# A change to a kernel

A Trainium2 kernel in Tile for eight cores. Each change is traced through the code before it is run; then its result is given, and at the end why.

## The reference

~~~python
import math
import jax, jax.numpy as jnp
from jax import lax
import numpy as np
D_MODEL = 1024
BATCH = 1
SEQ = 1024
DEPTH = 2
N_MIXERS = 2
N_POOL_LAYERS = (DEPTH + 1) // 2
N_MLSTM_LAYERS = DEPTH // 2
POOL_WINDOWS = (2, 4, 8, 16)
N_POOL_GROUPS = len(POOL_WINDOWS)
POOL_GROUP_DIM = D_MODEL // N_POOL_GROUPS
N_HEADS = 4
DV = D_MODEL // N_HEADS
DQK = DV // 2
CHUNK = 64
QK_W = N_HEADS * DQK
V_W = N_HEADS * DV
MLSTM_IN_W = 2 * QK_W + 2 * V_W + 2 * N_HEADS
D_FF = int(math.ceil(8 * D_MODEL / 3 / 256) * 256)
EPS = 1e-6
kernel_name = "hybrid_pool_mlstm_swiglu_trunk"
def rms_norm(x, g):
    xf = x.astype(jnp.float32)
    y = xf * lax.rsqrt(jnp.mean(xf * xf, axis=-1, keepdims=True) + EPS)
    return y.astype(x.dtype) * g
def pool_mixer(x, w, scale):
    B, S, D = x.shape
    xg = x.reshape(B, S, N_POOL_GROUPS, POOL_GROUP_DIM).astype(jnp.float32)
    cs = jnp.cumsum(xg, axis=1)
    pos = jnp.arange(1, S + 1, dtype=jnp.float32)
    outs = []
    for g, win in enumerate(POOL_WINDOWS):
        c = cs[:, :, g]
        prev = jnp.pad(c[:, :S - win], ((0, 0), (win, 0), (0, 0)))
        cnt = jnp.minimum(pos, float(win))[None, :, None]
        outs.append((c - prev) / cnt)
    pooled = jnp.stack(outs, axis=2) - xg
    y = jnp.einsum('bsgc,gcd->bsgd', pooled.astype(x.dtype), w).reshape(B, S, D)
    return y * scale
def mlstm_chunkwise(q, k, v, i_pre, logf):
    B, H, S, _ = q.shape
    nc = S // CHUNK
    def to_chunks(a):
        a = a.reshape(a.shape[:2] + (nc, CHUNK) + a.shape[3:])
        return jnp.moveaxis(a, 2, 0)
    xs = (to_chunks(q), to_chunks(k), to_chunks(v), to_chunks(i_pre), to_chunks(logf))
    causal = jnp.tril(jnp.ones((CHUNK, CHUNK), dtype=bool))
    def step(carry, inp):
        C, n, m = carry
        qc, kc, vc, ic, fc = inp
        b = jnp.cumsum(fc, axis=-1)
        log_d = b[..., :, None] - b[..., None, :] + ic[..., None, :]
        log_d = jnp.where(causal, log_d, -jnp.inf)
        log_inter = b + m[..., None]
        m_t = jnp.maximum(log_inter, jnp.max(log_d, axis=-1))
        d = jnp.exp(log_d - m_t[..., None])
        inter = jnp.exp(log_inter - m_t)
        s = jnp.einsum('bhtk,bhsk->bhts', qc, kc) * d
        num = inter[..., None] * jnp.einsum('bhtk,bhkv->bhtv', qc, C) \
            + jnp.einsum('bhts,bhsv->bhtv', s, vc)
        den = inter * jnp.einsum('bhtk,bhk->bht', qc, n) + jnp.sum(s, axis=-1)
        h = num / jnp.maximum(jnp.abs(den), jnp.exp(-m_t))[..., None]
        m_new = m_t[..., -1]
        decay = jnp.exp(b[..., -1] + m - m_new)
        w = jnp.exp(b[..., -1:] - b + ic - m_new[..., None])
        kw = kc * w[..., None]
        C_new = decay[..., None, None] * C + jnp.einsum('bhsk,bhsv->bhkv', kw, vc)
        n_new = decay[..., None] * n + jnp.sum(kw, axis=2)
        return (C_new, n_new, m_new), h
    init = (jnp.zeros((B, H, DQK, DV), jnp.float32),
            jnp.zeros((B, H, DQK), jnp.float32),
            jnp.zeros((B, H), jnp.float32))
    _, hs = lax.scan(step, init, xs)
    return jnp.moveaxis(hs, 0, 2).reshape(B, H, S, DV)
def mlstm_mixer(x, w_in, gate_bias, head_norm, w_out):
    B, S, _ = x.shape
    proj = x @ w_in
    q, k, v, o, gates = jnp.split(proj, [QK_W, 2 * QK_W, 2 * QK_W + V_W, 2 * QK_W + 2 * V_W], axis=-1)
    gates = gates.astype(jnp.float32) + gate_bias.astype(jnp.float32)
    i_pre = jnp.transpose(gates[..., :N_HEADS], (0, 2, 1))
    logf = jax.nn.log_sigmoid(jnp.transpose(gates[..., N_HEADS:], (0, 2, 1)))
    def heads(a, d):
        return jnp.transpose(a.reshape(B, S, N_HEADS, d), (0, 2, 1, 3)).astype(jnp.float32)
    qh = heads(q, DQK) * (DQK ** -0.5)
    kh = heads(k, DQK)
    vh = heads(v, DV)
    h = mlstm_chunkwise(qh, kh, vh, i_pre, logf)
    h = jnp.transpose(h, (0, 2, 1, 3))
    h = h * lax.rsqrt(jnp.mean(h * h, axis=-1, keepdims=True) + EPS)
    h = h.reshape(B, S, V_W).astype(x.dtype) * head_norm
    h = h * jax.nn.sigmoid(o)
    return h @ w_out
def swiglu(x, w_in, w_out):
    gu = x @ w_in
    g, u = gu[..., :D_FF], gu[..., D_FF:]
    return (jax.nn.silu(g) * u) @ w_out
def setup_float32(seed: int = 0) -> dict:
    key = jax.random.key(0)
    ks = jax.random.split(key, 16)
    f32 = jnp.float32
    nrm = lambda k, shape, s: jax.random.normal(k, shape, f32) * s
    fgate_bias = jnp.linspace(3.0, 6.0, N_HEADS, dtype=f32)
    gate_bias = jnp.concatenate([
        nrm(ks[6], (N_MLSTM_LAYERS, N_HEADS), 0.1),
        fgate_bias[None, :] + nrm(ks[7], (N_MLSTM_LAYERS, N_HEADS), 0.1)], axis=-1)
    return {
        "x": nrm(ks[0], (BATCH, SEQ, D_MODEL), 1.0),
        "pool_norm": 1.0 + nrm(ks[1], (N_POOL_LAYERS, D_MODEL), 0.02),
        "pool_w": nrm(ks[2], (N_POOL_LAYERS, N_POOL_GROUPS, POOL_GROUP_DIM, POOL_GROUP_DIM), POOL_GROUP_DIM ** -0.5),
        "pool_scale": 0.5 + nrm(ks[3], (N_POOL_LAYERS, D_MODEL), 0.05),
        "mlstm_norm": 1.0 + nrm(ks[4], (N_MLSTM_LAYERS, D_MODEL), 0.02),
        "mlstm_w_in": nrm(ks[5], (N_MLSTM_LAYERS, D_MODEL, MLSTM_IN_W), D_MODEL ** -0.5),
        "mlstm_gate_bias": gate_bias,
        "mlstm_head_norm": 1.0 + nrm(ks[8], (N_MLSTM_LAYERS, V_W), 0.02),
        "mlstm_w_out": nrm(ks[9], (N_MLSTM_LAYERS, V_W, D_MODEL), V_W ** -0.5),
        "ffn_norm": 1.0 + nrm(ks[10], (DEPTH, D_MODEL), 0.02),
        "ffn_w_in": nrm(ks[11], (DEPTH, D_MODEL, 2 * D_FF), D_MODEL ** -0.5),
        "ffn_w_out": nrm(ks[12], (DEPTH, D_FF, D_MODEL), D_FF ** -0.5),
        "final_norm": 1.0 + nrm(ks[13], (D_MODEL,), 0.02),
    }
def reference_float32(x, pool_norm, pool_w, pool_scale, mlstm_norm, mlstm_w_in, mlstm_gate_bias,
              mlstm_head_norm, mlstm_w_out, ffn_norm, ffn_w_in, ffn_w_out, final_norm):
    h = x
    for i in range(DEPTH):
        j = i // N_MIXERS
        if i % N_MIXERS == 0:
            h = h + pool_mixer(rms_norm(h, pool_norm[j]), pool_w[j], pool_scale[j])
        else:
            h = h + mlstm_mixer(rms_norm(h, mlstm_norm[j]), mlstm_w_in[j], mlstm_gate_bias[j],
                                mlstm_head_norm[j], mlstm_w_out[j])
        h = h + swiglu(rms_norm(h, ffn_norm[i]), ffn_w_in[i], ffn_w_out[i])
    return rms_norm(h, final_norm)
_drawn_inputs = setup_float32
def setup_float32(seed=0):
    import zlib
    import numpy as np
    out = dict(_drawn_inputs(seed))
    spreads = {}
    factors = {'pool_norm': 4.416, 'mlstm_norm': 3.206, 'mlstm_head_norm': 6.903, 'final_norm': 2.741}
    for name, (base, spread) in spreads.items():
        noise = np.random.default_rng([zlib.crc32(name.encode()), seed]).standard_normal(out[name].shape)
        drawn = base * np.exp(spread * noise) if base else spread * noise
        out[name] = __import__('jax').numpy.asarray(drawn.astype(out[name].dtype))
    for name, factor in factors.items():
        out[name] = (out[name] * factor).astype(out[name].dtype)
    return out
def setup_inputs():
    return {k: jnp.asarray(v).astype(jnp.bfloat16) for k, v in setup_float32(0).items()}
def reference(**inputs):
    out = reference_float32(**{k: v.astype(jnp.float32) for k, v in inputs.items()})
    return jax.tree.map(lambda v: v.astype(jnp.bfloat16), out)
~~~

## The kernel

This version passes the check below. Parts that the changes do not touch are left out, as marked.

~~~python
import numpy as np
import ml_dtypes
import concourse.bass as bass
from concourse import mybir
from concourse.libnrt import (
    PhysicalAddress,
    get_dma_mask_from_physical,
    logical_to_physical_core_id,
)
F32 = mybir.dt.float32
BF16 = mybir.dt.bfloat16
ACTF = mybir.ActivationFunctionType
# ... lines 13 to 15 left out
D = 1024
KB = 8
T = 256
DFF = 2816
FH = DFF // 2
NF = FH // 128
# ... lines 22 to 33 left out
def _band_tables():
    band = np.zeros((4, 128, 4, 144), np.float32)
    band1 = np.zeros((128, 4, 128), np.float32)
# ... lines 37 to 66 left out
def kernel(tc, ins, outs):
# ... lines 68 to 71 left out
    pr = pid // 2
# ... lines 73 to 80 left out
    band1_d = nc.inline_tensor(band1_np.astype(bft).reshape(128, 4 * 128), name="bandd")
# ... lines 82 to 86 left out
    with ExitStack() as es:
        es.enter_context(tc.manual_schedule(engines={mybir.EngineType.PE, mybir.EngineType.Activation, mybir.EngineType.DVE}))
        const = es.enter_context(tc.tile_pool(name="const", bufs=1))
        wpool = es.enter_context(tc.tile_pool(name="wts", bufs=1))
        act_p = es.enter_context(tc.tile_pool(name="acts", bufs=1))
        work = es.enter_context(tc.tile_pool(name="work", bufs=3))
        ps = es.enter_context(tc.tile_pool(name="psum", bufs=1, space=bass.MemoryType.PSUM))
        def bank(dt=F32):
            return ps.tile([128, 512 if dt == F32 else 1024], dt, name="bank", tag="bank", bufs=8)
        SYNC = mybir.DependencyInfo(mybir.DependencyClass.Sync, mybir.DependencyReason.DATA)
        x = ins["x"]
        identb = const.tile([128, 128], BF16, name="identb")
        xh = act_p.tile([16, D], BF16, name="xh", tag="vt")
        xb = act_p.tile([128, 2, D], BF16, name="xb", tag="og")
        band = act_p.tile([128, 4, 144], BF16, name="band", tag="gT")
        band1 = act_p.tile([128, 4, 128], BF16, name="band1", tag="kw")
# ... lines 103 to 126 stand in the diff
            depth = depth_now[0]
            inst = nc.sync.dma_start(dst, src)
            if len(loads) >= depth:
                tc.add_manual_dep(inst.ins, loads[-depth].ins.name, SYNC, reason="few loads in flight")
            loads.append(inst)
        w_in = ins["ffn_w_in"]
        w_out = ins["ffn_w_out"]
# ... lines 134 to 154 left out
        wm = ins["mlstm_w_in"]
        wgt = wpool.tile([128, KB, 4], BF16, name="wgt")
        tabs = const.tile([128, 3, 128], F32, name="tabs")
        tri, maskbig, identf = tabs[:, 0, :], tabs[:, 1, :], tabs[:, 2, :]
        gb = const.tile([128, 4], BF16, name="gb")
        coef = const.tile([128, 16], F32, name="coef")
        gfin = const.tile([128, D], BF16, name="gfin")
        def cols(off, n):
            return wm[0, :, bass.ds(off, n)].rearrange("(kb p) n -> p kb n", p=128)
        def small_loads():
            nc.sync.dma_start(tabs[:], tab_d[:, :].rearrange("p (a t) -> p a t", a=3))
            nc.sync.dma_start(gb[:, 0:2], ins["mlstm_gate_bias"][0, bass.ds(par * 2, 2)].partition_broadcast(128))
# ... lines 167 to 173 stand in the diff
        wv, wog = wvo[:, :, 0:512], wvo[:, :, 512:1024]
        wmo = wpool.tile([128, 4, D], BF16, name="wmo")
        nc.sync.dma_start(wgt[:, :, 0:2], cols(par * 2 + 3072, 2))
        nc.sync.dma_start(wgt[:, :, 2:4], cols(par * 2 + 3076, 2))
        for kh in range(2):
            ks = slice(kh * 4, kh * 4 + 4)
# ... lines 180 to 182 left out
        for kh in range(2):
            ks = slice(kh * 4, kh * 4 + 4)
# ... lines 185 to 195 left out
        ssq = const.tile([128, 4], F32, name="ssq")
# ... lines 197 to 199 left out
        lneps = const.tile([128, 1], F32, name="lneps")
        nc.vector.memset(lneps[:], float(np.log(EPS)))
        ones_d = const.tile([128, 128], BF16, name="ones_d")
        nc.vector.memset(ones_d[:], 1.0 / D)
        ones_h = const.tile([128, 128], BF16, name="ones_h")
        nc.vector.memset(ones_h[:], 1.0 / 256)
        onesf = const.tile([128, 128], F32, name="onesf")
        nc.vector.memset(onesf[:], 1.0)
        zer = const.tile([128, 128], F32, name="zer")
        nc.vector.memset(zer[:], 0.0)
        def keep_warm(n):
# ... lines 211 to 217 stand in the diff
        rs = const.tile([128, 4], F32, name="rs")
        def ssq_split(src, np_, c):
            nc.scalar.activation(junk[0][0:np_, :], src[:, 0:512], ACTF.Square, accum_out=ssq[0:np_, c : c + 1])
            nc.vector.scalar_tensor_tensor(
                junk[1][0:np_, :], src[:, 512:D], 1.0, src[:, 512:D], op0=ALU.mult, op1=ALU.mult, accum_out=ssv[0:np_, c : c + 1]
            )
        def rstd_small(dst, src):
            nc.scalar.activation(dst, src, ACTF.Ln, scale=1.0 / D, bias=epsb[:])
            nc.scalar.activation(dst, dst, ACTF.Exp, scale=-0.5)
        def transposes(b):
            xp = bank(BF16)
# ... lines 229 to 277 stand in the diff
            nc.scalar.activation(sq, src, ACTF.Square)
            return sq
        def norm_mm(sqp, sqs, n0, n1):
            n = n1 - n0
            for jj in range(n):
                nc.tensor.matmul(sqp, lhsT=ones_d[:], rhs=sqs[:, jj, :], start=n0 + jj == 0, stop=n0 + jj == KB - 1)
        def rstd(sqp, n):
            rb = work.tile([128, n], F32, name="rb", tag=f"rb{n}", bufs=2)
            nc.scalar.activation(rb[:], sqp, ACTF.Ln, bias=epsb[:])
            nc.scalar.activation(rb[:], rb[:], ACTF.Exp, scale=-0.5)
            return rb
        def scale_h(xn, gv, rb, hs):
            for j in range(KB):
# ... lines 291 to 318 stand in the diff
                norm_mm(sqp[:, 0:128], r[dq], dq * 4, dq * 4 + 4)
            rb = rstd(sqp[:, 0:128], 128)
            scale_h(xn, gv, rb, HS[hf])
        xn0 = act_p.tile([128, KB, T], BF16, name="xn0", tag="xn")
        a0 = act_p.tile([128, NF, T], BF16, name="a0", tag="ffa")
        fblk = [(c, i) for c, (b0, nb) in enumerate(CHUNKS) for i in range(nb)]
        def ffn0_mm(gus, fs, hs, by_k):
            order = [(f, half, k) for f in fs for half in range(2) for k in range(KB)]
            if by_k:
                order = [(f, half, k) for k in range(KB) for f in fs for half in range(2)]
            n = hs.stop - hs.start
            for f, half, k in order:
                c, i = fblk[f]
                nc.tensor.matmul(
# ... lines 333 to 339 stand in the diff
        def ffn0_act(gu, f):
# ... lines 341 to 362 stand in the diff
        rcv = act_p.tile([128, 3, 520], BF16, name="rcv")
        scv = act_p.tile([128, 3, 4], F32, name="scv")
        def pair_send(cc, pieces):
            for arm in tc.SwitchCoreId([POOL], n=128):
                dst = arm.pa.phys ^ 1
# ... lines 368 to 375 left out
        def quad_send(cc, src, dst, sem):
            for arm in tc.SwitchCoreId([POOL], n=128):
# ... lines 378 to 386 left out
                for k in range(3):
                    pa, _ = _bounce(arm.pa.phys, dsts[k])
                    transfers.append(
                        bass.RemoteDMATransfer(
                            dma_engine_mask=masks[k],
                            srcs=[src],
                            dsts=[bass.Dst(dst[:, k, :], rid=pa.rid, pnc=pa.pnc, write_sem=sem.sem)],
# ... lines 394 to 399 left out
        def out_half(mm, hf, hook1=None, hook2=None):
            hs = HS[hf]
            for dq in range(2):
# ... lines 403 to 410 left out
                hq = hT[:, dq * 4 : dq * 4 + 4, hs]
                nc.vector.tensor_tensor(hq, hq, op[:].rearrange("p (j t) -> p j t", j=4), op=ALU.add)
        def send_half(cc, rv, hf, sems):
            inc = pair_send(cc, [(rv[:, hf, dq, :], sb[:, hf, dq, :], sems[hf * 2 + dq]) for dq in range(2)])
            for dq in range(2):
                cc.wait_inc(sems[hf * 2 + dq], inc, acquire=[rv[:, hf, dq, :]])
        def recv_half(rv, hf):
            hs = HS[hf]
            r = []
            for dq in range(2):
                hq = hT[:, dq * 4 : dq * 4 + 4, hs]
                nc.vector.tensor_tensor(hq, hq, rv[:, hf, dq, :].rearrange("p (j t) -> p j t", j=4), op=ALU.add)
                r.append(square(hq, 4))
# ... lines 424 to 433 stand in the diff
            nc.scalar.preload_act_table_set(LNEXP)
            def mm_ffn0(j, o, hs):
                for c, (b0, nb) in enumerate(CHUNKS):
                    for i in range(nb):
                        f = b0 + i
                        nc.tensor.matmul(
                            o, lhsT=wo[0][c][:, i, j * 128 : (j + 1) * 128], rhs=a0[:, f, hs], start=f == 0, stop=f == NF - 1
                        )
            xm = act_p.tile([128, KB, T], BF16, name="xm", tag="xn")
            st = {}
            out_half(mm_ffn0, 0)
            send_half(cc, rv0, 0, cc.sems[0:4])
# ... lines 446 to 451 left out
            send_half(cc, rv0, 1, cc.sems[0:4])
# ... lines 453 to 458 left out
            qT = act_p.tile([128, 2, T], BF16, name="qT")
# ... lines 460 to 509 left out
            def gate_ln(tb):
                nc.scalar.activation(og[:, tb], og[:, tb], ACTF.Ln, bias=1.0)
                nc.scalar.activation(og[:, tb], og[:, tb], ACTF.Exp, scale=-1.0)
            def gate_hn(tb):
                for b in range(4):
                    nc.vector.tensor_scalar(og[:, tb, b, :], og[:, tb, b, :], hn[:, b : b + 1], None, op0=ALU.mult)
            def proj_o(tb):
                o = proj_T(wog, 4, HS[tb])
                nc.scalar.activation(og[:, tb], o, ACTF.Exp, scale=-1.0)
                gate_ln(tb)
                gate_hn(tb)
            gates_v(0)
            r1 = recv_half(rv0, 1)
            proj_k(0)
            cums(0)
# ... lines 525 to 530 stand in the diff
            cums(1)
            bcasts(1)
            sc = act_p.tile([128, 4], F32, name="sc")
            nc.vector.tensor_copy(sc[:, 2:4], Ml[:, :, T - 1])
            nc.vector.tensor_copy(sc[:, 0:2], Bb[:, :, T - 1])
            quad_send(cc, sc[:], scv[:], cc.sems[8])
            nam = work.tile([128, 2], F32, name="nam", bufs=1)
            nc.vector.tensor_scalar(nam[:], sc[:, 2:4], -1.0, None, op0=ALU.mult)
            wst = work.tile([128, 2, 2], F32, name="wst", bufs=1)
            for h in range(2):
                nc.scalar.activation(wst[:, :, h], atok[:, :, h], ACTF.Exp, bias=nam[:, h : h + 1])
            kw = act_p.tile([128, 2, 2, 128], BF16, name="kw", tag="kw")
# ... lines 543 to 575 left out
            quad_send(cc, msg[:], rcv[:], cc.sems[9])
# ... lines 577 to 581 left out
            nc.vector.tensor_tensor(
# ... lines 583 to 585 left out
                op=ALU.mult,
            )
            nc.vector.tensor_reduce(e4[:], pr4[:], axis=AX.X, op=ALU.add)
            nc.vector.tensor_tensor(e4[:, :, 0:3], e4[:, :, 0:3], amax, op=ALU.add)
            nc.vector.tensor_tensor(e4[:], e4[:], coef[:, 12:16].unsqueeze(1).to_broadcast([128, 2, 4]), op=ALU.add)
            mprev = work.tile([128, 2], F32, name="mprev", bufs=1)
            nc.vector.tensor_reduce(mprev[:], e4[:], axis=AX.X, op=ALU.max)
            nc.vector.tensor_tensor(e4[:], e4[:], mprev[:].unsqueeze(2).to_broadcast([128, 2, 4]), op=ALU.subtract)
            cf = work.tile([128, 2, 4], F32, name="cf", bufs=1)
            nc.scalar.activation(cf[:], e4[:], ACTF.Exp)
            dn = work.tile([128, 2, T], F32, name="dn", bufs=1)
            dp = work.tile([128, 2, T], F32, name="dp", bufs=1)
# ... lines 598 to 604 stand in the diff
            Ss = [bank(), bank()]
            def decay(hf):
                hs = HS[hf]
                for h in range(2):
                    nc.vector.tensor_scalar(dn[:, h, hs], Ml[:, h, hs], mprev[:, h : h + 1], 0.0, op0=ALU.subtract, op1=ALU.min)
                nc.scalar.activation(cM[:, :, hs], dn[:, :, hs], ACTF.Exp)
                for h in range(2):
                    nc.vector.tensor_scalar(dp[:, h, hs], Ml[:, h, hs], mprev[:, h : h + 1], 0.0, op0=ALU.subtract, op1=ALU.max)
                nc.scalar.activation(inter[:, :, hs], dp[:, :, hs], ACTF.Exp, scale=-1.0)
                nc.vector.tensor_tensor(qS[:, :, hs], qT[:, :, hs], cM[:, :, hs], op=ALU.mult)
                S = Ss[hf]
                nb = hf + 1
                for h in range(2):
# ... lines 618 to 624 stand in the diff
                else:
                    nc.vector.tensor_tensor(P0[:].rearrange("p h t -> p (h t)"), Ss[0][:, 0:256], A0[:].rearrange("p h t -> p (h t)"), op=ALU.mult)
            def emax(hf):
                hs = HS[hf]
# ... lines 629 to 644 stand in the diff
                for h in range(2):
                    ps_ = [P1[:, h, 0, :], P1[:, h, 1, :]] if hf else [P0[:, h, :]]
                    for dv in range(2):
                        o = num[:, (h * 2 + dv) * 128 : (h * 2 + dv + 1) * 128]
                        for tb, p_ in enumerate(ps_):
                            nc.tensor.matmul(
                                o, lhsT=vt[:, tb, h * 256 + dv * 128 : h * 256 + (dv + 1) * 128], rhs=p_, start=h + dv + tb == 0, stop=False, skip_group_check=True
                            )
# ... lines 653 to 671 stand in the diff
                sqn = work.tile([128, 512], BF16, name="sqn", tag="sq", bufs=4)
                nc.scalar.activation(sqn[:], num[:], ACTF.Square)
                d2 = work.tile([128, 256], F32, name="d2", tag="d2", bufs=2)
                nc.scalar.activation(d2[:], den[:, 0:256], ACTF.Square, scale=float(EPS**0.5))
                for h in range(2):
                    for dv in range(2):
                        i = h * 2 + dv
                        nc.tensor.matmul(
                            den[:, 256 + h * 128 : 384 + h * 128], lhsT=ones_h[:], rhs=sqn[:, i * 128 : (i + 1) * 128], start=dv == 0, stop=dv == 1, skip_group_check=True
                        )
                return d2
            nos = [work.tile([128, 512], F32, name=f"no{i}", tag=("no", "dn")[i], bufs=1) for i in range(2)]
            def post_b(hf, num, den, d2):
                dv2 = d2[:].rearrange("p (h t) -> p h t", h=2)
                nc.vector.tensor_tensor(dv2, dv2, em[:, :, HS[hf]], op=ALU.max)
                nc.vector.tensor_tensor(d2[:], d2[:], den[:, 256:512], op=ALU.add)
                nc.scalar.activation(d2[:], d2[:], ACTF.Ln)
                nc.scalar.activation(d2[:], d2[:], ACTF.Exp, scale=-0.5)
                nc.vector.tensor_tensor(nos[hf][:], num[:], og[:, hf].rearrange("p b t -> p (b t)"), op=ALU.mult)
            def post_c(hf, d2):
                nc.vector.tensor_tensor(
                    gT[:, :, HS[hf]].rearrange("p (h v) t -> p h v t", h=2),
                    nos[hf][:].rearrange("p (h v t) -> p h v t", h=2, v=2),
                    d2[:].rearrange("p (h t) -> p h t", h=2).unsqueeze(2).to_broadcast([128, 2, 2, 128]),
# ... lines 696 to 723 stand in the diff
                gu = bank()
                n = min(2, NF - f0)
                for k in range(KB):
                    for f in range(f0, f0 + n):
                        c, i = fblk[f]
                        for half in range(2):
                            o = gu[:, half * 256 + (f - f0) * 128 : half * 256 + (f - f0 + 1) * 128]
                            nc.tensor.matmul(
                                o,
                                lhsT=wi[1][c][half][:, k, i * 128 : (i + 1) * 128],
                                rhs=xn1[:, k, HS[tb]],
                                start=k == 0 and half == 0 and f == f0,
                                stop=k == KB - 1,
                                skip_group_check=True,
                            )
                return gu, n
            def in_act(tb, f0, gu, n):
                sg = work.tile([128, T], F32, name="sg", tag="sg", bufs=2)
                nc.scalar.activation(sg[:, 0 : n * 128], gu[:, 0 : n * 128], ACTF.Silu)
                v = lambda ap: ap.rearrange("p (a t) -> p a t", a=n)
                nc.vector.tensor_tensor(a1[:, f0 : f0 + n, HS[tb]], v(gu[:, 256 : 256 + n * 128]), v(sg[:, 0 : n * 128]), op=ALU.mult)
            g0 = in_mm(0, 0)
            gate_hn(1)
            post_b(1, *nd1, d21)
            post_c(1, d21)
# ... lines 749 to 760 stand in the diff
        def out_mm(tb, half):
            fo = bank()
            hs = slice(half * 512, (half + 1) * 512)
            for jj in range(4):
                nc.tensor.matmul(
                    fo[:, jj * 128 : (jj + 1) * 128], lhsT=hb[:, half * 4 + jj, HS[tb]], rhs=identb[:], start=jj == 0, stop=False, skip_group_check=True
                )
            for f, (c, i) in enumerate(fblk):
                nc.tensor.matmul(
                    fo[:], lhsT=a1[:, f, HS[tb]], rhs=wo[1][c][:, i, hs], start=False, stop=f == NF - 1, skip_group_check=True
# ... lines 771 to 775 left out
        def fsend(cc, tb, sems):
            pieces = []
            for half in range(2):
                hs = slice(half * 512, (half + 1) * 512)
                pieces.append((lambda p_, hs=hs: own(frv, 1 - p_, tb, hs), lambda p_, hs=hs: own(fsb, 1 - p_, tb, hs), sems[half]))
            inc = pair_send(cc, pieces)
            for half in range(2):
                cc.wait_inc(sems[half], inc, acquire=[frv[:, tb, half * 512 : (half + 1) * 512]])
# ... lines 784 to 797 left out
        def gather(cc, tb, yo, sems):
            for arm in tc.SwitchCoreId([POOL], n=512):
# ... lines 800 to 806 left out
                cc.remote_dma(
                    own(gat, r % 2, r // 2, tb, slice(0, D)), own(yo, r % 2, slice(0, D)), remote_sem=sems[r // 2], pid=pa.pnc, routing_id=pa.rid, dma_engine_mask=m
                )
                if r == 0:
                    for s in range(4):
                        cc.wait_inc(sems[s], 16, acquire=[gat[:, s, tb, :]])
            for s in range(4):
# ... lines 814 to 829 stand in the diff
                g_ = in_mm(1, f0)
                if n_ in (1, 2):
                    fadd(0, n_ - 1, fo[n_ - 1])
                in_act(1, f0, *g_)
            nc.scalar.preload_act_table_set(LNEXP)
            yo = fnorm(0)
            gather(cc, 0, yo, cc.sems[4:8])
            fo = [out_mm(1, half) for half in range(2)]
            fsend(cc, 1, cc.sems[2:4])
            for half in range(2):
                fadd(1, half, fo[half])
            yo = fnorm(1)
            gather(cc, 1, yo, cc.sems[8:12])
~~~

## The check

Each version is built for the chip and then run in the instruction-level simulator with its race detector on. The run must end, and the outputs must be finite and agree with the reference within bounds. A version can fail by a data race, a semaphore race, a deadlock, NaN or inf, wrong values, a read of memory that it has not written, or a refusal by the build. The simulator fills memory that was never written with NaN and refuses most reads of bytes that still belong to an earlier tile. Tile gives a tile its slot at its first write; tiles of one tag take their slots in the order in which the code first writes them, while other ready work may be reordered; a deadlock over slots is found when the kernel is built.

## Change 1, to the kernel above

~~~diff
--- before.py
+++ after.py
@@ -103,24 +103,26 @@
         bandh = const.tile([16, 4, 16], BF16, name="bandh")
         vrow = const.tile([44, 128], BF16, name="vrow")
         pw = wpool.tile([128, 4, 2, 256], BF16, name="pw", tag="pw")
-        vsrc = (("pool_norm", 0, 8), ("pool_scale", 0, 8), ("ffn_norm", 0, 8), ("mlstm_norm", 0, 8), ("ffn_norm", 1, 8), ("mlstm_head_norm", 0, 4))
+        vsrc = (("pool_norm", 0, 8), ("pool_norm", 0, 8), ("ffn_norm", 0, 8), ("mlstm_norm", 0, 8), ("ffn_norm", 1, 8), ("mlstm_head_norm", 0, 4))
         def vload(eng, i):
             nm, li, n = vsrc[i]
             eng.dma_start(vrow[i * 8 : i * 8 + n, :], ins[nm][li, :].rearrange("(r c) -> r c", c=128))
         pws = ins["pool_w"][0].rearrange("g (cb p) d -> p g cb d", p=128)
+        pws_ = act_p.tile([128, 4, 2, 256], BF16, name="pws", tag="fin")
+        sbc = act_p.tile([128, D], BF16, name="sbc", tag="fsb")
         nc.sync.dma_start(xb[:, 0, :], x[0, bass.ds(pr * T, 128), :])
         nc.scalar.dma_start(xh[:], x[0, bass.ds((pr * T + (D - 16)) % D, 16), :])
+        nc.sync.dma_start(xb[:, 1, :], x[0, bass.ds(pr * T + 128, 128), :])
         nc.scalar.dma_start(identb[:], ident_d[:, :])
+        vload(nc.sync, 0)
         nc.scalar.dma_start(band[:], band_d[bass.ds(pr, 1), :, :].rearrange("o s (g t) -> s (o g) t", g=4))
-        vload(nc.sync, 0)
-        vload(nc.sync, 1)
         nc.sync.dma_start(bandh[:], halo_d[bass.ds(pr, 1), :, :].rearrange("o s (g t) -> s (o g) t", g=4))
-        nc.sync.dma_start(xb[:, 1, :], x[0, bass.ds(pr * T + 128, 128), :])
         for i in range(2, 6):
             vload(nc.sync, i)
+        nc.sync.dma_start(band1[:], band1_d[:, :].rearrange("s (g t) -> s g t", g=4))
+        nc.sync.dma_start(sbc[:], ins["pool_scale"][0, :].partition_broadcast(128))
         for i in range(2):
             nc.sync.dma_start(pw[:, i * 2 : i * 2 + 2], pws[:, i * 2 : i * 2 + 2])
-        nc.sync.dma_start(band1[:], band1_d[:, :].rearrange("s (g t) -> s g t", g=4))
         loads = []
         depth_now = [4]
         def wload(dst, src):
@@ -167,7 +169,7 @@
             nc.sync.dma_start(gb[:, 2:4], ins["mlstm_gate_bias"][0, bass.ds(par * 2 + 4, 2)].partition_broadcast(128))
             nc.sync.dma_start(coef[:], coef_d[bass.ds(pr, 1), :].flatten().partition_broadcast(128))
         load_ffn(0, small_loads)
-        depth_now[0] = 2
+        depth_now[0] = 3
         wk = wpool.tile([128, KB, 256], BF16, name="wk")
         wq = wpool.tile([128, KB, 256], BF16, name="wq")
         wvo = wpool.tile([128, KB, 1024], BF16, name="wvo", tag="wvo")
@@ -211,7 +213,7 @@
             wps = bank()
             for _ in range(n):
                 nc.tensor.matmul(wps[:], lhsT=ones1[:], rhs=wrm[:], start=True, stop=True)
-        keep_warm(9)
+        keep_warm(14)
         junk = [act_p.tile([128, 512], BF16, name=f"junk{i}", tag=("yo", "yo1")[i]) for i in range(2)]
         ssv = const.tile([128, 4], F32, name="ssv")
         nc.vector.memset(ssv[:], 1.0)
@@ -229,49 +231,43 @@
             for j in range(KB):
                 nc.tensor.transpose(xp[:, j * 128 : (j + 1) * 128], xb[:, b, j * 128 : (j + 1) * 128], identb[:])
             return xp
+        vps = bank(BF16)
+        nc.tensor.transpose(vps[:, 0:44], vrow[:], identb[0:44, 0:44])
+        keep_warm(6)
         ssq_split(xb[:, 0, :], 128, 0)
         ssq_split(xh[:], 16, 1)
-        nc.vector.tensor_tensor(ssq[:, 0:2], ssq[:, 0:2], ssv[:, 0:2], op=ALU.add)
-        rstd_small(rs[:, 0:2], ssq[:, 0:2])
-        xps = [transposes(0)]
-        keep_warm(5)
+        ssq_split(xb[:, 1, :], 128, 2)
+        nc.vector.tensor_tensor(ssq[:, 0:3], ssq[:, 0:3], ssv[:, 0:3], op=ALU.add)
+        rstd_small(rs[:, 0:3], ssq[:, 0:3])
         vec = const.tile([128, 44], F32, name="vec")
-        g_pool, s_pool, g_ml, g_f = vec[:, 0:8], vec[:, 8:16], vec[:, 24:32], (vec[:, 16:24], vec[:, 32:40])
+        g_pool, g_ml, g_f = vec[:, 0:8], vec[:, 24:32], (vec[:, 16:24], vec[:, 32:40])
         hn = vec[:, 40:44]
+        nc.vector.tensor_copy(vec[:], vps[:, 0:44])
         bs0 = act_p.tile([128, 4, 144], BF16, name="bs0", tag="qI")
         bs1 = const.tile([128, 4, 128], BF16, name="bs1")
         bsh = const.tile([16, 4, 16], BF16, name="bsh")
         nc.vector.tensor_scalar(bs0[:], band[:], rs[:, 0:1], None, op0=ALU.mult)
         nc.vector.tensor_scalar(bsh[:], bandh[:], rs[0:16, 1:2], None, op0=ALU.mult)
-        xT = act_p.tile([128, KB, T], BF16, name="xT", tag="fin")
+        nc.vector.tensor_scalar(bs1[:], band1[:], rs[:, 2:3], None, op0=ALU.mult)
         HS = (slice(0, 128), slice(128, 256))
         ALLT = slice(0, T)
-        def xT_copy(b):
-            nc.scalar.copy(xT[:, :, HS[b]], xps[b][:].rearrange("p (j t) -> p j t", j=KB))
         hT = act_p.tile([128, KB, T], F32, name="hT")
         pooled = act_p.tile([128, KB, T], BF16, name="pooled", tag="sb")
-        def pool_band(hf):
-            hs = HS[hf]
-            pps = [bank(), bank()]
-            for q in range(2):
-                for jj in range(4):
-                    j = q * 4 + jj
-                    g = j // 2
-                    o = pps[q][:, jj * 128 : (jj + 1) * 128]
-                    js = slice(j * 128, (j + 1) * 128)
-                    bsd = bs1[:, g, :] if hf else bs0[:, g, 0:128]
-                    nc.tensor.matmul(o, lhsT=xb[:, hf, js], rhs=bsd, start=True, stop=False, skip_group_check=True)
-                    if hf:
-                        nc.tensor.matmul(o[:, 0:16], lhsT=xb[:, 0, js], rhs=bs0[:, g, 128:144], start=False, stop=True, skip_group_check=True)
-                    else:
-                        nc.tensor.matmul(o[:, 0:16], lhsT=xh[:, js], rhs=bsh[:, g, :], start=False, stop=True, skip_group_check=True)
-            if hf == 0:
-                vps = bank(BF16)
-                nc.tensor.transpose(vps[:, 0:44], vrow[:], identb[0:44, 0:44])
-                nc.vector.tensor_copy(vec[:], vps[:, 0:44])
-            for jj in range(4):
-                nc.scalar.activation(pooled[:, jj, hs], pps[0][:, jj * 128 : (jj + 1) * 128], ACTF.Copy, scale=g_pool[:, jj : jj + 1])
-                nc.vector.tensor_scalar(pooled[:, 4 + jj, hs], pps[1][:, jj * 128 : (jj + 1) * 128], g_pool[:, 4 + jj : 5 + jj], None, op0=ALU.mult)
+        def pool_band(g):
+            pp = bank()
+            for cb in range(2):
+                j = g * 2 + cb
+                o = pp[:, cb * T : (cb + 1) * T]
+                js = slice(j * 128, (j + 1) * 128)
+                nc.tensor.matmul(o[:, 0:144], lhsT=xb[:, 0, js], rhs=bs0[:, g, :], start=True, stop=False, skip_group_check=True)
+                nc.tensor.matmul(o[:, 128:256], lhsT=xb[:, 1, js], rhs=bs1[:, g, :], start=False, stop=False, skip_group_check=True)
+                nc.tensor.matmul(o[:, 0:16], lhsT=xh[:, js], rhs=bsh[:, g, :], start=False, stop=True, skip_group_check=True)
+            for cb in range(2):
+                j = g * 2 + cb
+                if g % 2:
+                    nc.vector.tensor_scalar(pooled[:, j, :], pp[:, cb * T : (cb + 1) * T], g_pool[:, j : j + 1], None, op0=ALU.mult)
+                else:
+                    nc.scalar.activation(pooled[:, j, :], pp[:, cb * T : (cb + 1) * T], ACTF.Copy, scale=g_pool[:, j : j + 1])
         def square(src, n):
             sq = work.tile([128, 512], BF16, name="sq", tag="sq", bufs=4)
             sq = sq[:].rearrange("p (j t) -> p j t", j=n)
@@ -291,28 +287,31 @@
                 nc.vector.scalar_tensor_tensor(
                     xn[:, j, hs], hT[:, j, hs], gv[:, j : j + 1], rb[:], op0=ALU.mult, op1=ALU.mult
                 )
-        def pool_mix(hf):
-            hs = HS[hf]
-            r = []
-            for q in range(2):
-                yp = bank()
-                for jj in range(4):
-                    g, db = q * 2 + jj // 2, jj % 2
-                    for cb in range(2):
-                        nc.tensor.matmul(
-                            yp[:, jj * 128 : (jj + 1) * 128],
-                            lhsT=pw[:, g, cb, db * 128 : (db + 1) * 128],
-                            rhs=pooled[:, g * 2 + cb, hs],
-                            start=cb == 0,
-                            stop=cb == 1,
-                        )
-                for jj in range(4):
-                    j = q * 4 + jj
-                    nc.vector.scalar_tensor_tensor(
-                        hT[:, j, hs], yp[:, jj * 128 : (jj + 1) * 128], s_pool[:, j : j + 1], xT[:, j, hs], op0=ALU.mult, op1=ALU.add
+        sqs = []
+        def pool_mix(g):
+            yp = bank()
+            for db in range(2):
+                j = g * 2 + db
+                o = yp[:, db * T : (db + 1) * T]
+                for cb in range(2):
+                    nc.tensor.matmul(
+                        o, lhsT=pws_[:, g, cb, db * 128 : (db + 1) * 128], rhs=pooled[:, g * 2 + cb, :], start=cb == 0, stop=False, skip_group_check=True
                     )
-                r.append(square(hT[:, q * 4 : q * 4 + 4, hs], 4))
-            return r
+                for b in range(2):
+                    nc.tensor.matmul(
+                        o[:, HS[b]], lhsT=xb[:, b, j * 128 : (j + 1) * 128], rhs=identb[:], start=False, stop=b == 1, skip_group_check=True
+                    )
+            hq = hT[:, g * 2 : g * 2 + 2, :]
+            yv = yp[:].rearrange("p (j t) -> p j t", j=2)
+            sq = work.tile([128, 512], BF16, name="sq", tag="sq", bufs=4)
+            sqv = sq[:].rearrange("p (j t) -> p j t", j=2)
+            if g % 2 == 0:
+                nc.vector.tensor_copy(hq, yv)
+                nc.vector.tensor_tensor(sqv, hq, hq, op=ALU.mult)
+            else:
+                nc.scalar.copy(hq, yv)
+                nc.scalar.activation(sqv, yv, ACTF.Square)
+            sqs.append(sqv)
         def norm_half(r, hf, xn, gv):
             sqp = bank()
             for dq in range(2):
@@ -333,7 +332,7 @@
                     gus[f][:, half * T + hs.start : half * T + hs.stop],
                     lhsT=wi[0][c][half][:, k, i * 128 : (i + 1) * 128],
                     rhs=xn0[:, k, hs],
-                    start=k == 0 and half == 0 if by_k else k == 0,
+                    start=k == 0 and (half == 0 or not by_k),
                     stop=k == KB - 1,
                     skip_group_check=True,
                 )
@@ -341,22 +340,22 @@
             sg = work.tile([128, T], F32, name="sg", tag="sg", bufs=2)
             nc.scalar.activation(sg[:], gu[:, 0:T], ACTF.Silu)
             nc.vector.tensor_tensor(a0[:, f, :], gu[:, T : 2 * T], sg[:], op=ALU.mult)
-        xT_copy(0)
-        pool_band(0)
-        ssq_split(xb[:, 1, :], 128, 2)
-        nc.vector.tensor_tensor(ssq[:, 2:3], ssq[:, 2:3], ssv[:, 2:3], op=ALU.add)
-        rstd_small(rs[:, 2:3], ssq[:, 2:3])
-        nc.vector.tensor_scalar(bs1[:], band1[:], rs[:, 2:3], None, op0=ALU.mult)
-        ra = pool_mix(0)
-        xps.append(transposes(1))
-        pool_band(1)
-        norm_half(ra, 0, xn0, g_f[0])
-        xT_copy(1)
-        gus = {f: bank() for f in range(5)}
-        ffn0_mm(gus, (0, 1), HS[0], True)
-        rb_ = pool_mix(1)
-        ffn0_mm(gus, (2, 3, 4), HS[0], False)
-        norm_half(rb_, 1, xn0, g_f[0])
+        for g in range(4):
+            nc.vector.tensor_tensor(
+                pws_[:, g], pw[:, g], sbc[:, g * 256 : (g + 1) * 256].unsqueeze(1).to_broadcast([128, 2, 256]), op=ALU.mult
+            )
+            pool_band(g)
+            if g:
+                pool_mix(g - 1)
+        pool_mix(3)
+        keep_warm(3)
+        sqp0 = bank()
+        for g in range(4):
+            norm_mm(sqp0[:, 0:T], sqs[g], g * 2, g * 2 + 2)
+        keep_warm(4)
+        rb0 = rstd(sqp0[:, 0:T], T)
+        scale_h(xn0, g_f[0], rb0, ALLT)
+        gus = {}
         sb = act_p.tile([128, 2, 2, 512], BF16, name="sb", tag="sb")
         rv0 = act_p.tile([128, 2, 2, 512], BF16, name="rv0", tag="rv0")
         rv1 = act_p.tile([128, 2, 2, 512], BF16, name="rv1", tag="rv1")
@@ -424,10 +423,12 @@
             return r
         shared = [rv0[:], rv1[:], rcv[:], scv[:]]
         with tc.collective(replica_groups=GROUPS, shared_outs=shared, sems=10, alternate_barrier_sems=True) as cc:
-            ffn0_mm(gus, (0, 1, 2, 3, 4), HS[1], False)
-            for f in range(5):
+            for f in range(2):
+                gus[f] = bank()
+            ffn0_mm(gus, (0, 1), ALLT, True)
+            for f in range(2):
                 ffn0_act(gus[f], f)
-            for f in range(5, NF):
+            for f in range(2, NF):
                 gus[f] = bank()
                 ffn0_mm(gus, (f,), ALLT, False)
                 ffn0_act(gus[f], f)
@@ -525,6 +526,8 @@
             proj_q(0)
             bcasts(0)
             norm_half(r1, 1, xm, g_ml)
+            frv = act_p.tile([128, 2, D], BF16, name="frv", tag="rv0")
+            nc.vector.memset(frv[:], 0.0)
             proj_o(0)
             gates_v(1)
             proj_k(1)
@@ -598,7 +601,7 @@
             cM = act_p.tile([128, 2, T], BF16, name="cM")
             inter = act_p.tile([128, 2, T], BF16, name="inter")
             em = work.tile([128, 2, T], F32, name="em", bufs=1)
-            qI = act_p.tile([128, 2, T], BF16, name="qI", tag="qI")
+            qI = act_p.tile([128, 2, 3, T], BF16, name="qI", tag="qI")
             qS = act_p.tile([128, 2, T], BF16, name="qS")
             P0 = act_p.tile([128, 2, 128], BF16, name="P0")
             P1 = act_p.tile([128, 2, 2, 128], BF16, name="P1")
@@ -618,7 +621,6 @@
                     for tb in range(nb):
                         i = h * nb + tb
                         nc.tensor.matmul(S[:, i * 128 : (i + 1) * 128], lhsT=kT[:, h, HS[tb]], rhs=qS[:, h, hs], start=True, stop=True)
-                nc.vector.tensor_tensor(qI[:, :, hs], qT[:, :, hs], inter[:, :, hs], op=ALU.mult)
             def weigh(hf):
                 if hf:
                     nc.vector.tensor_tensor(P1[:].rearrange("p h b t -> p (h b t)"), Ss[1][:], A1[:].rearrange("p h b t -> p (h b t)"), op=ALU.mult)
@@ -629,16 +631,17 @@
                 for h in range(2):
                     nc.vector.scalar_tensor_tensor(em[:, h, hs], Ml[:, h, hs], mprev[:, h : h + 1], Bb[:, h, hs], op0=ALU.max, op1=ALU.add)
                 nc.scalar.activation(em[:, :, hs], em[:, :, hs], ACTF.Exp, bias=lneps[:], scale=-2.0)
-            cacc = work.tile([128, 514], F32, name="cacc", bufs=1)
-            cpv = act_p.tile([128, 514], BF16, name="cpv")
-            hv = [slice(h * 257, h * 257 + 257) for h in range(2)]
+            def scale_q(hf):
+                for h in range(2):
+                    for k in range(3):
+                        nc.vector.scalar_tensor_tensor(
+                            qI[:, h, k, HS[hf]], qT[:, h, HS[hf]], cf[:, h, k : k + 1], inter[:, h, HS[hf]], op0=ALU.mult, op1=ALU.mult
+                        )
             decay(0)
-            for h in range(2):
-                nc.scalar.activation(cacc[:, hv[h]], rcv[:, 0, hv[h]], ACTF.Copy, scale=cf[:, h, 0:1])
             weigh(0)
-            for h in range(2):
-                nc.vector.scalar_tensor_tensor(cacc[:, hv[h]], rcv[:, 1, hv[h]], cf[:, h, 1:2], cacc[:, hv[h]], op0=ALU.mult, op1=ALU.add)
-                nc.vector.scalar_tensor_tensor(cpv[:, hv[h]], rcv[:, 2, hv[h]], cf[:, h, 2:3], cacc[:, hv[h]], op0=ALU.mult, op1=ALU.add)
+            scale_q(0)
+            emax(0)
+            decay(1)
             def numden(hf):
                 hs = HS[hf]
                 num, den = bank(), bank()
@@ -653,19 +656,20 @@
                     for tb, p_ in enumerate(ps_):
                         nc.tensor.matmul(den[:, h * 128 : (h + 1) * 128], lhsT=ones1[:], rhs=p_, start=h + tb == 0, stop=False, skip_group_check=True)
                 for h in range(2):
-                    for dv in range(2):
-                        o = num[:, (h * 2 + dv) * 128 : (h * 2 + dv + 1) * 128]
+                    for k in range(3):
+                        for dv in range(2):
+                            o = num[:, (h * 2 + dv) * 128 : (h * 2 + dv + 1) * 128]
+                            nc.tensor.matmul(
+                                o, lhsT=rcv[:, k, h * 257 + dv * 128 : h * 257 + (dv + 1) * 128], rhs=qI[:, h, k, hs], start=False, stop=k == 2, skip_group_check=True
+                            )
                         nc.tensor.matmul(
-                            o, lhsT=cpv[:, h * 257 + dv * 128 : h * 257 + (dv + 1) * 128], rhs=qI[:, h, hs], start=False, stop=True, skip_group_check=True
+                            den[:, h * 128 : (h + 1) * 128],
+                            lhsT=rcv[:, k, h * 257 + 256 : h * 257 + 257].to_broadcast([128, 128]),
+                            rhs=qI[:, h, k, hs],
+                            start=False,
+                            stop=k == 2,
+                            skip_group_check=True,
                         )
-                    nc.tensor.matmul(
-                        den[:, h * 128 : (h + 1) * 128],
-                        lhsT=cpv[:, h * 257 + 256 : h * 257 + 257].to_broadcast([128, 128]),
-                        rhs=qI[:, h, hs],
-                        start=False,
-                        stop=True,
-                        skip_group_check=True,
-                    )
                 return num, den
             gT = act_p.tile([128, 4, T], BF16, name="gT", tag="gT")
             def post_a(hf, num, den):
@@ -696,28 +700,28 @@
                     op=ALU.mult,
                 )
             nd0 = numden(0)
-            emax(0)
             keep_warm(3)
             d20 = post_a(0, *nd0)
-            decay(1)
+            keep_warm(8)
             post_b(0, *nd0, d20)
             weigh(1)
             post_c(0, d20)
-            keep_warm(6)
             def mm_ml(j, o, hs):
                 for b in range(4):
                     nc.tensor.matmul(o, lhsT=wmo[:, b, j * 128 : (j + 1) * 128], rhs=gT[:, b, hs], start=b == 0, stop=b == 3)
             xn1 = act_p.tile([128, KB, T], BF16, name="xn1", tag="xn")
             out_half(mm_ml, 0)
             send_half(cc, rv1, 0, cc.sems[4:8])
+            scale_q(1)
             nd1 = numden(1)
-            gate_ln(1)
             d21 = post_a(1, *nd1)
-            emax(1)
             r0 = recv_half(rv1, 0)
-            keep_warm(4)
+            keep_warm(3)
             norm_half(r0, 0, xn1, g_f[1])
             keep_warm(3)
+            gate_ln(1)
+            emax(1)
+            hb = wpool.tile([128, KB, T], BF16, name="hb", tag="pw")
             FS = list(range(0, NF, 2))
             a1 = act_p.tile([128, NF, T], BF16, name="a1", tag="ffa")
             def in_mm(tb, f0):
@@ -749,12 +753,10 @@
             g1 = in_mm(0, 2)
             out_half(mm_ml, 1)
             send_half(cc, rv1, 1, cc.sems[4:8])
+            nc.scalar.activation(hb[:, :, HS[0]], hT[:, :, HS[0]], ACTF.Copy, scale=0.5)
             in_act(0, 0, *g0)
             in_act(0, 2, *g1)
         gat = wpool.tile([128, 4, 2, D], BF16, name="gat", tag="wvo")
-        frv = act_p.tile([128, 2, D], BF16, name="frv", tag="rv0")
-        nc.vector.memset(frv[:], 0.0)
-        hb = act_p.tile([128, KB, T], BF16, name="hb", tag="rv1")
         fsb = act_p.tile([128, 2, D], BF16, name="fsb", tag="fsb")
         fin = [act_p.tile([128, D], F32, name=f"fin{i}", tag=("fin", "fin1")[i]) for i in range(2)]
         fss = work.tile([128, 4], F32, name="fss", bufs=1)
@@ -814,16 +816,15 @@
                 eng = nc.sync if s % 2 == 0 else nc.sync
                 eng.dma_start(out[0, (s * 2 + tb) * 128 : (s * 2 + tb + 1) * 128, :], gat[:, s, tb, :], cond=pid == 0)
         with tc.collective(replica_groups=GROUPS, shared_outs=[frv[:], gat[:]], sems=12, alternate_barrier_sems=True) as cc:
-            g2, g3 = in_mm(0, 4), in_mm(0, 6)
+            g2, g3, g4 = in_mm(0, 4), in_mm(0, 6), in_mm(0, 8)
             nc.scalar.preload_act_table_set(LNEXP)
             r1 = recv_half(rv1, 1)
             norm_half(r1, 1, xn1, g_f[1])
             in_act(0, 4, *g2)
             in_act(0, 6, *g3)
-            for f0 in FS[4:]:
-                in_act(0, f0, *in_mm(0, f0))
-                hs = HS[(f0 - 8) // 2]
-                nc.scalar.activation(hb[:, :, hs], hT[:, :, hs], ACTF.Copy, scale=0.5)
+            in_act(0, 8, *g4)
+            in_act(0, 10, *in_mm(0, 10))
+            nc.scalar.activation(hb[:, :, HS[1]], hT[:, :, HS[1]], ACTF.Copy, scale=0.5)
             fo = [out_mm(0, half) for half in range(2)]
             fsend(cc, 0, cc.sems[0:2])
             for n_, f0 in enumerate(FS):
~~~

### Trace

1. Hunks in order.
 - Loads: `vsrc[1]` becomes `("pool_norm", 0, 8)`. New tiles are `pws_` (tag "fin") and `sbc` (tag "fsb"). The calls of `vload` and the other loads are reordered.
 - `depth_now[0]` goes from 2 to 3.
 - `keep_warm` goes from 9 to 14.
 - Norm and pool: `vps` transpose earlier, one `rs[:, 0:3]`, `pool_band(g)` per group with one PSUM bank, `xT` gone.
 - `pool_mix(g)`: residual added on the PE, scale folded into `pws_`, squares collected in `sqs`.
 - `ffn0_mm`: the `start` expression. The driver becomes a loop over four groups with `sqp0`, `rb0` (tag "rb256") and `gus` of two banks.
 - `frv` (tag "rv0") and its memset move into the first collective.
 - `qI` grows to [128, 2, 3, T]. `cacc` and `cpv` go, `scale_q` comes, and `numden` reads `rcv` directly.
 - `emax`, `decay`, `gate_ln` and `keep_warm` move. `hb` moves to `wpool`, tag "pw".
 - Tail: `g4` is held as well, and the `hb` copies are split in two.

2. Loads of `vrow`. The tile is `[44, 128]`, and `vload(eng, i)` writes `vrow[i * 8 : i * 8 + n, :]`. Old calls: `vload(nc.sync, 0)`, `vload(nc.sync, 1)`, then `for i in range(2, 6)`. New calls: `vload(nc.sync, 0)` and the same loop. Rows written: i=0 gives 0..7, i=2 gives 16..23, i=3 gives 24..31, i=4 gives 32..39, i=5 gives 40..43. Is there another writer of rows 8..15? The diff removes `vload(nc.sync, 1)` and adds no replacement. The duplicate entry in `vsrc[1]` has no call that uses it. Unprinted lines are unchanged, and the old code loaded i=1 in a printed line; no printed line memsets `vrow`. Rows 8..15 therefore have no visible writer.

3. Does anything read those rows? `nc.tensor.transpose(vps[:, 0:44], vrow[:], identb[0:44, 0:44])` reads all 44 partitions. The name `s_pool` is gone, so columns 8..15 of `vec` have no later consumer, but the read itself remains. The Trainium skill's TensorE page describes the PE transpose as a matmul of the data against identity; as ordinary arithmetic, NaN times 0 would spread over every column of `vps`. If values merely pass through, columns 8..15 are NaN, and `nc.vector.tensor_copy(vec[:], vps[:, 0:44])` reads them as well. Either way the transpose takes bytes that were never written, at the start of the kernel, on every schedule. This is a fault; the other places follow.

4. Other new loads. `sbc` is written by `ins["pool_scale"][0, :].partition_broadcast(128)`, 1024 bf16 on each of 128 partitions. A source may repeat in a DMA. `pws_[:, g]` is [128, 2, 256], and its operand `sbc[:, g * 256 : (g + 1) * 256]` broadcasts over cb. Group 0 takes channels 0..255, group 3 takes 768..1023, which is the output channel d. All four groups are written before `pool_mix(g)` reads them, so the folding of scale is right.

5. `rs` columns. `ssq_split` fills columns 0, 1 and 2. Column 1 covers 16 partitions only, and `ssv` is memset to 1.0. The `ssq` initialisation would lie in lines 197 to 199, left out; the old code already added column 1 over all partitions, but column 2 was always full. Nothing new is read.

6. PSUM in `pool_band`. For cb=0, the first matmul with `start=True` covers columns 0..143 and clears the bits of the bank. The second covers 128..255: it adds on 128..143 and overwrites 144..255. The third adds on 0..15. For cb=1, `start=True` at 256..399 clears all bits again, but cb=0 is finished and its data stays, as the Trainium skill's PSUM page states that only bits are cleared. The second adds at 384..399 and overwrites 400..511. Closed.

7. PSUM in `pool_mix`. db=0 starts on columns 0..255, the second cb adds, then two identity matmuls add x transposed on 0..127 and 128..255. db=1 repeats at 256..511. Output is y·scale + x. Even groups evacuate on VectorE, odd ones on ScalarE; in the odd case both reads of `yp` are on the same engine. `sqs` uses four "sq" slots for four groups, all consumed by `norm_mm` afterwards with n0 = 0, 2, 4, 6. Start falls at 0 and stop at 7. Closed.

8. `ffn0_mm` start. With `by_k` true: `k == 0 and half == 0`, so half 1 overwrites on cleared bits. With `by_k` false: `k == 0` for each half, and half 0 is complete by then. Unchanged in value.

9. mLSTM. The old path summed cf·rcv into `cpv` and multiplied by qT·inter. The new path sums over k of rcv_k against qT·cf_k·inter, which is the same sum. `scale_q(1)` reads `inter[:, :, HS[1]]`, written by `decay(1)`, which now stands before `numden(0)`. `emax(0)` and `emax(1)` precede `post_b(0)` and `post_b(1)`. `gate_ln(1)` still precedes `gate_hn(1)`. The slot of `qI` grows by 1920 bytes over `bs0` (3072 against 1152), `rb256` adds 2048 if no other line uses it, and the removal of `cacc` and `cpv` gives back 3084. Growth is small and the total cannot be formed.

10. `frv` shares tag "rv0" while `rv0` is in `shared_outs` of the open collective. The memset stands after `recv_half(rv0, 1)`, the last printed read, and both arrivals have been waited for in `send_half`. Could the exit of the collective hold `rv0`? The code that would tell is not printed; this stays possible, not shown.

11. `hb` in tag "pw" is 4096 bytes, as is `pw`, whose last reader is the `pws_` multiplication. The first copy takes `HS[0]` after `recv_half(rv1, 0)`; the second takes `HS[1]` after `recv_half(rv1, 1)`. Each precedes its `out_mm`. In the tail `g2`, `g3`, `g4` and `sqp` hold four of eight banks. Closed.

12. Weighing. Step 3 is certain on every schedule and sits near the first PE work; step 10 is only a possibility. The forecast is that the transpose reads rows 8..15 of `vrow`, never written, and the check stops there. As that memory holds NaN, a report of NaN is the nearest alternative label.

Verdict before the run: it reads memory that it has not written, or goes out of bounds (chance of passing: 5 in 100).

### Result

The version produced NaN or inf.

~~~text
concourse.bass_interp.WorkerFailure: Worker process crashed during simulation: 1 (exit code 1), 2 (exit code 1), 4 (exit code 1), 5 (exit code 1), 6 (exit code 1), 7 (exit code 1), 8 (exit code 1)
Worker 1 raised bass_rust.NonfiniteError: bank_276 has 1024 nan elements, 18.181818181818183%
(The other workers' errors are in this exception's `raised`, and on stderr.)
~~~

## Trying a fix

Step 3 found it. Worker 1's count of 1024 is 128 partitions times the 8 unwritten columns 8..15, and 18.18% is 8 of the 44 columns of `vps`, so `bank_276` is likely its bank. The repair must supply a write of `vrow` rows 8..15 before the transpose.

~~~diff
--- before.py
+++ after.py
@@ -118,5 +118,5 @@
         nc.scalar.dma_start(band[:], band_d[bass.ds(pr, 1), :, :].rearrange("o s (g t) -> s (o g) t", g=4))
         nc.sync.dma_start(bandh[:], halo_d[bass.ds(pr, 1), :, :].rearrange("o s (g t) -> s (o g) t", g=4))
-        for i in range(2, 6):
+        for i in range(1, 6):
             vload(nc.sync, i)
         nc.sync.dma_start(band1[:], band1_d[:, :].rearrange("s (g t) -> s g t", g=4))
~~~

The loop now writes rows 8..39 as four blocks of eight and rows 40..43, and the first call writes rows 0..7, so all 44 rows hold finite data and no column offset moves. It adds one small load of `pool_norm` and no space. The build had already passed. What remains is a fault in the later code that the stop hid, most likely around `frv` in the slot of `rv0`; that looks ordered by its readers. Chance of passing: 87 in 100.

The patched version passed the check.

The run confirms that loading rows 8..15 of `vrow` suffices, and no second fault appeared, around `frv` or elsewhere; the patched version was not run on a chip. A write of those rows was not the only possible repair, as the try's "must" says: a table packed without them, with a transpose and a copy that cover only written rows, would also remove the read. The patch cures the read of unwritten rows and takes no line of the change's new schedule back. It gives up one load: `i = 1` fetches `pool_norm` a second time, into rows whose columns of `vec` no printed line uses.

## Why change 1 failed

The check's description supplies the deciding rule: memory never written holds NaN. A transpose or copy of a whole tile reads every row it names, used later or not. In the original kernel `vload(nc.sync, 1)` filled the rows with `pool_scale`.

On a chip those columns would hold stale bytes that nothing printed consumes, so by the printed code only the checker objects (not run).

The trace in hindsight. The forecast of failure was right. Steps 2 and 3 decided it. The report came as NaN in a bank, step 12's named alternative, not as a refused read. The count settles step 3's either/or: the NaN stayed in its own columns, with no spread.

Step 1 is false in "the `hb` copies are split in two": the old loop over `FS[4:]` already made one copy for each half, and the change only moves them apart.

Step 4 is false in "All four groups are written before `pool_mix(g)` reads them": `pool_mix(0)` runs at g = 1, with only groups 0 and 1 written; each group precedes its own read.

Step 10 is false in "both arrivals have been waited for in `send_half`": `wait_inc` executes nothing there, and the later reads of `rv0` wait. The placement of `frv` that it doubted is in the patched version too, which passed, so the simulator raised no objection there.

Step 5 rested in part on left-out lines.

To carry over. When a change drops one load of a packed table, list the rows still written against every row that a whole-tile transpose or copy reads, even when no later line uses the missing rows.
